# A change to a kernel

A Trainium2 kernel in raw Bass. Each change is traced through the code before it is run; then its result is given, and at the end why.

## The inputs

From the reference program:

~~~python
D_MODEL = 1024
BATCH = 1
SEQ = 128
DEPTH = 4
DEC_BATCH = 1
DEC_SEQ = 128
PAST_LEN = 128
GRID_W = 64
N_MIXERS = 3
N_DN = (DEPTH + 2) // 3
N_SC = (DEPTH + 1) // 3
N_NA = DEPTH // 3
N_DENSE = (DEPTH + 1) // 2
N_MOE = DEPTH // 2
DN_DK = 128
DN_DV = 128
DN_HEADS = D_MODEL // DN_DK
DN_CONV = 3
DN_CHUNK = 64
SC_CONV = 3
NA_HD = 64
NA_HEADS = D_MODEL // NA_HD
WIN_H = 8
WIN_W = 16
NA_QB = WIN_W
NA_KB = 2 * WIN_W
D_FF = 2816
N_EXPERTS = 8
TOP_K = 2
D_FF_EXPERT = 1408
EPS = 1e-6
NEG_INF = -1e30
kernel_name = "hybrid_diffusion_trunk_step"
~~~

The reference program's inputs, by name, type and shape:

~~~text
x_prompt: float32 [1, 128, 1024]
x_sample: float32 [1, 128, 1024]
state_dn: float32 [1, 2, 2, 8, 128, 128]
cache_na_k: float32 [1, 1, 16, 128, 64]
cache_na_v: float32 [1, 1, 16, 128, 64]
c: float32 [1, 1024]
c_ctx: float32 [1024]
ada_w: float32 [4, 1024, 6144]
ada_b: float32 [4, 6144]
norm_mix: float32 [4, 1024]
norm_ffn: float32 [4, 1024]
dn_w_in: float32 [2, 1024, 4096]
dn_w_ab: float32 [2, 1024, 32]
dn_conv: float32 [2, 3, 3072]
dn_a_log: float32 [2, 2, 8]
dn_dt_bias: float32 [2, 2, 8]
dn_norm: float32 [2, 128]
dn_w_out: float32 [2, 1024, 1024]
sc_w_in: float32 [1, 1024, 3072]
sc_conv: float32 [1, 3, 1024]
sc_w_out: float32 [1, 1024, 1024]
na_w_qkv: float32 [1, 1024, 3072]
na_q_norm: float32 [1, 64]
na_k_norm: float32 [1, 64]
na_rpb: float32 [1, 16, 15, 31]
na_w_out: float32 [1, 1024, 1024]
ff_w_gu: float32 [2, 1024, 5632]
ff_w_down: float32 [2, 2816, 1024]
moe_router: float32 [2, 1024, 8]
moe_w_gu: float32 [2, 8, 1024, 2816]
moe_w_down: float32 [2, 8, 1408, 1024]
~~~

## The kernel

This version passes the check below. Parts that the changes do not touch are left out, as marked.

~~~python
from contextlib import ExitStack
import numpy as np
import concourse.bass as bass
from concourse import mybir
ALU = mybir.AluOpType
ACT = mybir.ActivationFunctionType
AX = mybir.AxisListType
F32 = mybir.dt.float32
P = 128
DM = 1024
KC = DM // P
T = 128
NT = 2 * T
# ... lines 14 to 17 left out
DFF, DFE, NE, TOP_K = 2816, 1408, 8, 2
# ... lines 19 to 22 left out
SLOTS = 11
SLOT = 3072
# ... lines 25 to 27 left out
C_ID, C_ONE, C_TF, C_TB, C_BLK, C_NAM, C_LEV = 0, 128, 256, 384, 512, 640, 768
C_RK = C_LEV + LEV * 2 * P
NCONST = C_RK + NE * NE
def shape_constants():
# ... lines 32 to 47 left out
    c[:, C_RK:] = (np.arange(NE)[:, None] > np.arange(NE)[None, :]).reshape(-1)
    return c
# ... lines 50 to 56 stand in the diff
            for _ in range(n):
                while ptr in held:
                    ptr = (ptr + 1) % SLOTS
                landed[ptr] += 16 * dmas
                self.slot.append(ptr)
                self.before.append(holder[ptr])
                self.arrived.append(landed[ptr])
                holder[ptr] = ("unit", len(self.slot) - 1)
                ptr = (ptr + 1) % SLOTS
        for l in range(DEPTH):
            f = {}
            if KIND[l] != "sc":
# ... lines 69 to 75 stand in the diff
            if KIND[l] != "sc":
                for s in held:
                    holder[s] = ("scratch", k)
# ... lines 79 to 85 stand in the diff
def trunk(nc, a, outs):
    y_p, y_s, new_dn, new_k, new_v = outs
    with ExitStack() as ctx:
        def sb(name, shape):
            return ctx.enter_context(nc.sbuf_tensor(name, shape, F32))
        def sem(name):
            return ctx.enter_context(nc.semaphore(name))
        ring = sb("ring", [P, SLOTS, SLOT])
        xT = sb("xT", [P, KC, NT])
        hT = sb("hT", [P, KC, NT])
        cst = sb("cst", [P, NCONST])
        par = sb("par", [P, 9, P])
        mod = sb("mod", [P, 6 * KC, 2])
# ... lines 99 to 102 left out
        work = sb("work", [P, 10240])
        wab = sb("wab", [P, KC, 32])
        rout = sb("rout", [P, KC, NE])
        arow = sb("arow", [P, 32])
        sm = sb("sm", [P, 24, 32])
        ps = ctx.enter_context(nc.psum_tensor("ps", [P, 8, 512], F32))
        rpad = nc.dram_tensor("rpb_rows", (NH * 3, GRID_W * 127), F32, kind="Internal").ap()
        ident = cst[:, C_ID:C_ID + P]
        ones = cst[:, C_ONE:C_ONE + P]
        tri = [cst[:, C_TF:C_TF + P], cst[:, C_TB:C_TB + P]]
# ... lines 113 to 118 left out
        def wk(off, *dims):
            n = int(np.prod(dims))
            assert off + n <= 10240
            v = work[:, off:off + n]
            if len(dims) == 1:
                return v
            names = "abcd"[:len(dims)]
            return v.rearrange("p (%s) -> p %s" % (" ".join(names), " ".join(names)),
                               **dict(zip(names, dims)))
        def scratch(l, off, *dims):
# ... lines 129 to 136 left out
        mixT = wk(0, KC, NT)
        W1, W2, W3, W4 = 2048, 4096, 6144, 8192
        xtok = wk(0, 2, DM)
# ... lines 140 to 148 stand in the diff
        qT, kT, zT = wk(W1, KC, NT), wk(W2, KC, NT), wk(W3, KC, NT)
        vtok = wk(W4, H, 2, P)
        ktok = hT[:, 0:4, :].rearrange("p a b -> p (a b)").rearrange("p (h n) -> p h n", h=H)
# ... lines 152 to 154 left out
        slot_in = [sem(f"slot_in{i}") for i in range(SLOTS)]
        consts_in, x_in, par_in = sem("consts_in"), sem("x_in"), sem("par_in")
        small_in = sem("small_in")
        s0_in, ctx_in, rpb_in, rpb_rows, bias_in = (sem("s0_in"), sem("ctx_in"), sem("rpb_in"),
                                                    sem("rpb_rows"), sem("bias_in"))
        state_out = [sem("state_out0"), sem("state_out1")]
        kv_out, y_out = sem("kv_out"), sem("y_out")
# ... lines 162 to 183 stand in the diff
        SL0 = {0: 0, 3: 12}
        L20 = {0: 0, 2: 12, 3: 20}
# ... lines 186 to 192 stand in the diff
            return 3 if j >= 3 else {0: 2, 1: 2, 2: 5}[j]
        def nth(hd, k):
# ... lines 195 to 197 left out
        def sv(i, *dims):
            n = int(np.prod(dims))
            v = sm[:, i, 0:n]
            if len(dims) == 1:
                return v
            names = "abcd"[:len(dims)]
            return v.rearrange("p (%s) -> p %s" % (" ".join(names), " ".join(names)),
                               **dict(zip(names, dims)))
        DTB, EXPA, U_, BCP, MAX0, AU, EX, LN1, EB, G_, B1, BETA, GC, TG, EG, KD, NEG_EG, BKD = range(18)
        LG, CMB, MX4, GQ = 18, 19, 20, 21
# ... lines 208 to 225 left out
        def pair(t, w):
            return t[:, 2 * w:2 * w + 2, :].rearrange("p c n -> p (c n)")
        block = ctx.enter_context(nc.Block())
        @block.sync
        def _(sp):
# ... lines 231 to 241 stand in the diff
                    sp.wait_ge(kv_out, 32)
                else:
                    sp.wait_ge(d_mix, 4 if m == 0 else 12)
                    for out in state_out:
                        sp.wait_ge(out, 64 if m == 0 else 128)
            def panel(n, w, n0, width):
                slot_free(n)
# ... lines 249 to 260 stand in the diff
                    panel(f["ada"] + i, a["ada_w"][l], 384 * i, 384)
                w_in, w_out = {"dn": (a["dn_w_in"][l // 3], a["dn_w_out"][l // 3]),
# ... lines 263 to 268 left out
                    panel(f["out"] + i, w_out, 256 * i, 256)
                n0 = f["ffn"]
# ... lines 271 to 295 stand in the diff
            sp.wait_ge(y_out, 32)
        @block.gpsimd
        def _(po):
            def rows(k, r0, src):
                po.dma_start(prow[r0:r0 + src.shape[0], k, 0:src.shape[1]], src).then_inc(par_in, 16)
# ... lines 301 to 310 left out
            for half in range(2):
                for r, nm in enumerate(("na_q_norm", "na_k_norm")):
                    po.dma_start(prow[r:r + 1, 6, half * HD:(half + 1) * HD], a[nm]).then_inc(par_in, 16)
            rows(8, 0, a["c_ctx"].rearrange("(n p) -> n p", p=P))
            rows(8, 8, a["c"][0].rearrange("(n p) -> n p", p=P))
            def dn_small(j):
                po.dma_start(wab[:], a["dn_w_ab"][j].rearrange("(k p) n -> p k n", p=P)).then_inc(small_in, 16)
                po.dma_start(arow[0:1, 0:16], a["dn_a_log"][j:j + 1].rearrange("o d h -> o (d h)")) \
                    .then_inc(small_in, 16)
                po.dma_start(arow[0:1, 16:32], a["dn_dt_bias"][j:j + 1].rearrange("o d h -> o (d h)")) \
# ... lines 321 to 327 stand in the diff
                        .then_inc(s0_in, 16)
                for h in range(H):
                    po.wait_ge(a_o, H * i + h + 1)
# ... lines 331 to 333 left out
            po.memset(rpb_sb[0:48, :], 0.0).then_inc(o_z, 1)
            po.wait_ge(o_z, 1)
# ... lines 336 to 338 left out
            po.wait_ge(rpb_in, 16 * NH)
            po.dma_start(rpad.rearrange("r (c u) -> r c u", u=127),
# ... lines 341 to 347 stand in the diff
                    src = bass.AP(rpad.tensor, (r2 - r + 1) * GRID_W * 127 + 63,
# ... lines 349 to 355 stand in the diff
            po.wait_ge(d_vt, VT0[2] + 2)
            po.dma_start(new_v[0, 0].rearrange("h t d -> t h d"),
                         na_vtok[:, 0, :].rearrange("p (h d) -> p h d", h=NH)).then_inc(kv_out, 16)
            po.wait_ge(d_kt, KT0[2] + 2)
            po.dma_start(new_k[0, 0].rearrange("h t d -> t h d"),
                         ktok_na.rearrange("p (h d) -> p h d", h=NH)).then_inc(kv_out, 16)
            po.wait_ge(kv_out, 32)
            dn_small(1)
            dn_states(3)
            po.dma_start(rout[:], a["moe_router"][1].rearrange("(k p) n -> p k n", p=P)).then_inc(small_in, 16)
            for out in state_out:
                po.wait_ge(out, 8 * H * len(DN_LAYERS))
        @block.tensor
        def _(pe):
            def mm(out, lhsT, rhs, start=True, stop=True, **kw):
                return pe.matmul(out, lhsT, rhs, start=start, stop=stop, **kw)
            def arrive(n):
                pe.wait_ge(slot_in[PLAN.slot[n]], PLAN.arrived[n])
# ... lines 374 to 498 left out
                    def f(h, p, hd, X, Y, Z):
                        if lev == 0:
                            pe.wait_ge(d_qd, hd + 1)
                            pe.wait_ge(a_qe, hd + 1)
                        else:
                            pe.wait_ge(d_u, nth(hd, lev - 1))
                        for c, d, g in combos():
                            ins = pe.transpose(cols(X, c), UU(l, p)[:, c, :], ident)
                        ins.then_inc(p_t, 1)
                    return f
                def s_m(lev):
                    def f(h, p, hd, X, Y, Z):
                        pe.wait_ge(a_t, nth(hd, lev - 1))
                        for c, d, g in combos():
                            ins = mm(cols(X, c), AT(l, p)[:, c, :], TT(l, p)[:, c, :])
                        ins.then_inc(p_m, 1)
                    return f
                def s_mu(lev):
                    def f(h, p, hd, X, Y, Z):
                        pe.wait_ge(d_m, nth(hd, lev - 1))
                        for c, d, g in combos():
                            ins = mm(cols(Y, c), MM(l, p)[:, c, :], UU(l, p)[:, c, :])
                        ins.then_inc(p_mu, 1)
# ... lines 522 to 574 left out
            def attention(l):
# ... lines 576 to 639 left out
                for j in range(KC):
                    if j + 1 < KC:
# ... lines 642 to 669 stand in the diff
                    if not first or j >= 3:
                        pe.wait_ge(d_act, it * SLOTS + (c0 + j - last_in(j) + 1))
                    w = ring[:, PLAN.slot[n], 0:2 * KC * P].rearrange("p (v k n) -> p v k n", v=2, k=KC)
                    for v in range(2):
                        for k in range(KC):
                            if first and j == 0 and v == 0:
                                pe.wait_ge(d_h, 8 * (2 * l + 1) + k + 1)
                                pe.wait_ge(a_h, 8 * (2 * l + 1) + k + 1)
                            ins = mm(ps[:, FB[j % 3], v * NT:(v + 1) * NT], w[:, v, k, :], hT[:, k, :],
                                     k == 0, k == KC - 1)
# ... lines 680 to 687 stand in the diff
                                 act_s[:, j % 3, :], start and k % 2 == 0, stop, skip_group_check=True)
                    return ins.then_inc(unit_done, 1)
                gate_up(0, 0, True)
# ... lines 691 to 700 left out
            for l in range(DEPTH):
                ada(l)
                norm(2 * l)
# ... lines 704 to 710 stand in the diff
                    g, ch = m // 2, 4 * (m % 2) + c
                    ins = pe.transpose(ps[:, [0, 1, 6, 7][m], c * P:(c + 1) * P], xT[:, ch, g * P:(g + 1) * P], ident)
                ins.then_inc(p_fin, 1)
        @block.scalar
        def _(act):
            chained = [0]
            def link(ins):
                chained[0] += 1
                ins.then_inc(a_chain, 1)
                act.wait_ge(a_chain, chained[0])
            def f(out, in_, fn, **kw):
                return act.activation(out, in_, fn, **kw)
# ... lines 723 to 726 left out
            f(csil[:].rearrange("p g k -> p (g k)"), par[:, 8, 0:16], ACT.Silu).then_inc(a_pro, 1)
            def norm(s):
                for half in range(2):
                    if s > 0:
                        act.wait_ge(d_x, 4 * s - 2 + 2 * half)
                    else:
                        act.wait_ge(d_pro, 6)
                    f(hT[:, 4 * half:4 * half + 4, :], xT[:, 4 * half:4 * half + 4, :], ACT.Square).then_inc(a_sq, 1)
                act.wait_ge(p_ss, s + 1)
                link(f(rstd[:], ps[:, 7, 0:NT], ACT.Ln, scale=1.0 / DM, bias=eps[:, 0:1]))
                f(rstd[:], rstd[:], ACT.Exp, scale=-0.5).then_inc(a_rs, 1)
# ... lines 738 to 824 left out
            def attention(l):
                u = PLAN.first[l]["in"]
                dest = [pair(t, w) for t in (qT, kT, mixT) for w in range(4)]
                for w in range(12):
                    act.wait_ge(unit_done, u + w + 1)
                    f(dest[w], ps[:, w % 2, :], ACT.Copy).then_inc(a_pj, 1)
# ... lines 831 to 849 left out
                def after(j):
                    p = j % 2
                    act.wait_ge(p_pt, j + 1)
                    f(PT(p)[:, 0, :], ps[:, 4, 0:384], ACT.Copy).then_inc(a_pt, 1)
                    act.wait_ge(p_av, j + 1)
                    f(mixT[:, j, :], ps[:, 6 + p, 0:NT], ACT.Copy).then_inc(a_mix, 1)
                soft(0)
                for j in range(KC):
                    expo(j)
# ... lines 859 to 874 stand in the diff
                        act.wait_ge(d_act, it * SLOTS + (c0 + j - last_in(j) + 1))
# ... lines 876 to 889 stand in the diff
            def link(ins):
                chained[0] += 1
                ins.then_inc(d_chain, 1)
                dve.wait_ge(d_chain, chained[0])
            tt, ts, stt, cp = dve.tensor_tensor, dve.tensor_scalar, dve.scalar_tensor_tensor, dve.tensor_copy
            dve.memset(eps[:], EPS)
            for b in range(4):
                dve.wait_ge(p_pro, b + 1)
                cp(pair(xT, b), ps[:, 2 + b, :]).then_inc(d_pro, 1)
# ... lines 899 to 904 left out
            ts(sv(GQ, 2)[:, 0:1], ones[:, 0:1], float(HD) ** -0.5, None, ALU.mult).then_inc(d_pro, 2)
            def modulation(l):
                dve.wait_ge(d_x, 8 * l)
                for i in range(17):
                    if i < 16:
                        dve.wait_ge(unit_done, PLAN.first[l]["ada"] + i + 1)
                        if i >= 2:
                            dve.wait_ge(p_at, 16 * l + i - 1)
                        cp(ada_rows[:, i % 2, :], ps[:, i % 2, 0:384]).then_inc(d_ae, 1)
# ... lines 914 to 936 left out
            def residual(b, bank, col):
# ... lines 938 to 942 left out
                ins.then_inc(d_x, 1)
            def out_proj(l):
                for i in range(4):
                    dve.wait_ge(unit_done, PLAN.first[l]["out"] + i + 1)
# ... lines 947 to 953 left out
            def conv2(ys, xs, ws):
                def v(t):
                    return t.rearrange("p (g n) -> p g n", g=2)
                for tap, first in ((1, True), (0, False), (2, False)):
# ... lines 958 to 963 left out
                    if tap != 2:
                        link(ins)
                return ins
            def bc(x, d, n):
# ... lines 968 to 974 stand in the diff
                    ins = dve.memset(CB(l, b)[:, :, :, 129:130], 0.0)
                ins.then_inc(d_conv, 1)
# ... lines 977 to 990 left out
                ts(sv(MAX0, 32), sv(U_, 32), 0.0, None, ALU.max).then_inc(d_gate, 1)
                dve.wait_ge(rpb_rows, 16)
                for m in range(4):
                    dve.wait_ge(p_vt, VT0[l] + m + 1)
                    cp(vtok[:, 2 * m:2 * m + 2].rearrange("p h g n -> p (h g n)"), ps[:, 4 + m % 2, :]).then_inc(d_vt, 1)
                for w in range(8):
                    t = pair(qT if w < 4 else kT, w % 4)
                    dve.wait_ge(a_l2r, L20[l] + w + 1)
                    stt(t, t, float(P) ** -0.5 if w < 4 else 1.0, RS(l, w % 2), ALU.mult, ALU.mult).then_inc(d_l2, 1)
# ... lines 1000 to 1015 left out
                def col(k, d, g, h):
                    n = (2 * d + g) * H + h
                    return sv(k, 32)[:, n:n + 1]
# ... lines 1019 to 1050 left out
                    def f(h, p, hd, X, Y, Z):
                        dve.wait_ge(p_m, nth(hd, lev - 1))
                        halves(ps4(X), level(lev), MM(l, p), ALU.mult).then_inc(d_m, 1)
                    return f
                def s_u(lev):
                    def f(h, p, hd, X, Y, Z):
                        dve.wait_ge(p_mu, nth(hd, lev - 1))
                        tt(UU(l, p), UU(l, p), ps4(Y), ALU.subtract).then_inc(d_u, 1)
# ... lines 1059 to 1112 left out
            def attention(l):
# ... lines 1114 to 1122 left out
                for w in range(8):
                    t = pair(qT if w < 4 else kT, w % 4)
                    dve.wait_ge(a_l2r, L20[l] + w + 1)
                    stt(t, t, sv(GQ, 2)[:, 1:2] if w < 4 else par[:, 6, 1:2], RS(l, w % 2),
                        ALU.mult, ALU.mult).then_inc(d_l2, 1)
                for m in range(2):
                    dve.wait_ge(p_kt, KT0[l] + m + 1)
                    cp(ktok_na[:, 512 * m:512 * m + 512], ps[:, 4 + m, :]).then_inc(d_kt, 1)
                def local(j):
# ... lines 1132 to 1138 left out
                    mx = sv(MX4, 32)[:, 8 * p:8 * p + 4]
                    dve.tensor_reduce(mx[:, 0:2], SS(p)[:, :, 0:2 * P], AX.X, ALU.max)
                    link(dve.tensor_reduce(mx[:, 2:4], SS(p)[:, :, 2 * P:3 * P], AX.X, ALU.max))
                    ts(mx, mx, -1.0, None, ALU.mult).then_inc(d_max, 1)
# ... lines 1143 to 1153 left out
                for j in range(KC):
                    if j + 1 < KC:
                        local(j + 1)
# ... lines 1157 to 1167 stand in the diff
                tt(rk[:, 0], other, own, ALU.is_gt)
                link(tt(rk[:, 1], other, own, ALU.is_equal))
                lower = cst[:, C_RK:C_RK + 64].rearrange("p (e f) -> p e f", e=NE)
                for g in range(2):
# ... lines 1172 to 1204 stand in the diff
                    for j in range(SLOTS):
                        unit(it, j, False)
                dve.wait_ge(unit_done, PLAN.first[l]["ffn"] + SLOTS * revs)
                for b in range(4):
                    residual(b, 2 + b, 40)
            for l in range(DEPTH):
                modulation(l)
                norm(2 * l)
# ... lines 1213 to 1219 stand in the diff
_INS = ["x_prompt", "x_sample", "state_dn", "cache_na_k", "cache_na_v", "c", "c_ctx", "ada_w", "ada_b",
# ... lines 1221 to 1237 left out
~~~

## The check

Each version is built for the chip and then run in the instruction-level simulator with its race detector on. The run must end, and the outputs must be finite and agree with the reference within bounds. A version can fail by a data race, a semaphore race, a deadlock, NaN or inf, wrong values, a read of memory that it has not written, or a refusal by the build. The simulator fills memory that was never written with NaN and refuses most reads of bytes that still belong to an earlier tile.

## Change 1, to the kernel above

~~~diff
--- before.py
+++ after.py
@@ -50,7 +50,7 @@
 class Plan:
     def __init__(self):
         self.first, self.slot, self.before, self.arrived = [], [], [], []
-        self.scratch, self.scratch_before = {}, {}
+        self.scratch, self.scratch_before, self.moe_slot, self.moe_before = {}, {}, {}, {}
         holder, landed, ptr, held, k = [None] * SLOTS, [0] * SLOTS, 0, [], 0
         def add(n, dmas):
             nonlocal ptr
@@ -69,7 +69,9 @@
                 s0 = ptr if ptr + SCR <= SLOTS else 0
                 held = list(range(s0, s0 + SCR))
                 self.scratch[l] = s0
-                self.scratch_before[l] = max([holder[s][1] for s in held if holder[s]], default=None)
+                kinds = [holder[x] for x in held if holder[x]]
+                self.scratch_before[l] = ("moe" if any(k == "moe" for k, _ in kinds) else
+                                          max([m for _, m in kinds], default=None))
             for name, n, d in (("ada", 16, 1), ("in", {"dn": 16, "sc": 12, "na": 12}[KIND[l]], 1), ("out", 4, 1)):
                 f[name] = len(self.slot)
                 add(n, d)
@@ -79,7 +81,13 @@
                 k += 1
             held = []
             f["ffn"] = len(self.slot)
-            add(SLOTS * (2 if l % 2 == 0 else NE), 3)
+            if l % 2 == 0:
+                add(SLOTS * (DFF // DFE), 3)
+            else:
+                self.moe_slot[l] = [(ptr + j) % SLOTS for j in range(SLOTS)]
+                self.moe_before[l] = [holder[x] for x in self.moe_slot[l]]
+                for j, x in enumerate(self.moe_slot[l]):
+                    holder[x] = ("moe", j)
             self.first.append(f)
 PLAN = Plan()
 DN_LAYERS = [l for l in range(DEPTH) if KIND[l] == "dn"]
@@ -140,9 +148,18 @@
         prow = wk(2048, 9, P)
         gate_s = wk(W1, 3, NT)
         act_s = wk(W1 + 768, 3, NT)
-        rk = wk(W1 + 1536, 2, 2, NE * NE).rearrange("p a b (e f) -> p a b e f", e=NE)
-        comb_b = wk(W2, NE, NT)
         ada_rows = wk(W2, 2, 384)
+        h_tok = wk(0, 2, DM)
+        xg = wk(2048, KC, P)
+        y_sum = wk(3072, KC, NT)
+        y_e = wk(5120, DM)
+        G_sel, G_cmb = wk(6144, 2, P), wk(6400, 2, P)
+        S_cmb = wk(6656, NT)
+        mg_s, ma_s, ma_T = wk(6912, 2, P), wk(7168, 2, P), wk(7424, 2, P)
+        iota = wk(7680, P)
+        slotv, combv = wk(7808, 2, 2 * NE + 1), wk(7842, 2, 2 * NE + 1)
+        rk = wk(7876, 2, 2, NE * NE).rearrange("p a b (e f) -> p a b e f", e=NE)
+        rounds = wk(8132, 1).bitcast(mybir.dt.int32)
         sc_b, sc_c = wk(W1, 2, 2, NT), wk(W1 + 1024, 2, 2, NT)
         sc_cu = wk(W2, 2, 2, 2, 130)
         sc_y = wk(W3, 2, 2, NT)
@@ -162,22 +179,27 @@
         unit_done = sem("unit_done")
         p_pro, p_ss, p_gu, p_ab, p_at = (sem("p_" + n) for n in ("pro", "ss", "gu", "ab", "at"))
         d_ae, d_ar = sem("d_ae"), sem("d_ar")
-        p_l2, p_vt, p_kt, p_ct, p_rt, p_cb, p_fin = (sem("p_" + n) for n in ("l2", "vt", "kt", "ct", "rt", "cb", "fin"))
+        p_l2, p_vt, p_kt, p_ct, p_fin = (sem("p_" + n) for n in ("l2", "vt", "kt", "ct", "fin"))
         p_kk, p_m, p_mu, p_t, p_ks, p_y, p_z, p_tz, p_o = (
             sem("p_" + n) for n in ("kk", "m", "mu", "t", "ks", "y", "z", "tz", "o"))
         p_s, p_pt, p_av = sem("p_s"), sem("p_pt"), sem("p_av")
         d_chain, d_pro, d_mod, d_x, d_h, d_prod, d_act, d_mix, d_conv, d_l2, d_vt, d_kt, d_ct = (
             sem("d_" + n) for n in ("chain", "pro", "mod", "x", "h", "prod", "act", "mix", "conv", "l2",
                                     "vt", "kt", "ct"))
-        d_gate, d_lg, d_comb, d_fin = sem("d_gate"), sem("d_lg"), sem("d_comb"), sem("d_fin")
+        d_gate, d_fin = sem("d_gate"), sem("d_fin")
         d_dec, d_qd, d_m, d_u, d_r0, d_y, d_z, d_v = (
             sem("d_" + n) for n in ("dec", "qd", "m", "u", "r0", "y", "z", "v"))
         d_loc, d_max, d_p, d_pt = (sem("d_" + n) for n in ("loc", "max", "p", "pt"))
         a_chain, a_pro, a_sq, a_rs, a_h, a_pj, a_sl, a_silu, a_l2sq, a_l2r, a_gate = (
             sem("a_" + n) for n in ("chain", "pro", "sq", "rs", "h", "pj", "sl", "silu", "l2sq", "l2r", "gate"))
-        a_dec, a_qe, a_t, a_o, a_lg, a_cb = (sem("a_" + n) for n in ("dec", "qe", "t", "o", "lg", "cb"))
+        a_dec, a_qe, a_t, a_o = (sem("a_" + n) for n in ("dec", "qe", "t", "o"))
         a_cp, a_exp, a_pt, a_mix = (sem("a_" + n) for n in ("cp", "exp", "pt", "mix"))
         o_z = sem("o_z")
+        moe_in = [sem(f"moe_in{x}") for x in range(SLOTS)]
+        S = {n: sem(f"m_{n}") for n in
+             ("p_gu", "p_tr", "p_down", "p_sc", "p_st", "p_ga", "p_ht", "p_rt",
+              "a_silu", "a_at", "a_y", "a_s", "a_xg", "a_ht", "a_lg",
+              "d_act", "d_y", "d_sc", "d_gc", "d_g", "d_xg", "d_ht", "d_sel", "d_np", "d_lg")}
         ctx.enter_context(nc.allow_non_contiguous_dma("weight panels and small parameters"))
         IN_UNITS = {"dn": 16, "sc": 12, "na": 12}
         PJ0 = {0: 0, 1: 16, 2: 24, 3: 36}
@@ -186,7 +208,7 @@
         VT0, KT0 = {0: 0, 2: 4, 3: 8}, {0: 0, 2: 2, 3: 4}
         MIX0 = {0: 0, 1: 4, 3: 8}
         SMALL = {0: 48, 1: 64, 3: 112}
-        FFN0 = [0, 22, 110, 132]
+        FFN0 = {0: 0, 2: 22}
         FB = [0, 1, 7]
         ROWS = [64, 64, 64, 64, 73, 24, 2, 73, 16]
         def last_in(j):
@@ -231,11 +253,15 @@
             sp.dma_start(cst[:], a["consts"]).then_inc(consts_in, 16)
             sp.dma_start(xtok[:, 0, :], a["x_prompt"][0]).then_inc(x_in, 16)
             sp.dma_start(xtok[:, 1, :], a["x_sample"][0]).then_inc(x_in, 16)
+            done = [0]
             def slot_free(n):
                 if PLAN.before[n] is None:
                     return
-                kind, m = PLAN.before[n]
-                if kind == "unit":
+                free(*PLAN.before[n])
+            def free(kind, m):
+                if kind == "moe":
+                    sp.wait_ge(S["p_down"], done[0] * SLOTS + (m - SLOTS + 1))
+                elif kind == "unit":
                     sp.wait_ge(unit_done, m + 1)
                 elif m == 1:
                     sp.wait_ge(a_mix, KC)
@@ -249,12 +275,12 @@
                 dst = ring[:, PLAN.slot[n], 0:KC * width].rearrange("p (k n) -> p k n", k=KC)
                 sp.dma_start(dst, w[:, n0:n0 + width].rearrange("(k p) n -> p k n", p=P)) \
                     .then_inc(slot_in[PLAN.slot[n]], 16)
-            def ffn_unit(s, gate, up, down):
+            def ffn_unit(s, landed, gate, up, down):
                 g = ring[:, s, 0:KC * P].rearrange("p (k n) -> p k n", k=KC)
                 v = ring[:, s, KC * P:2 * KC * P].rearrange("p (k n) -> p k n", k=KC)
-                sp.dma_start(g, gate).then_inc(slot_in[s], 16)
-                sp.dma_start(v, up).then_inc(slot_in[s], 16)
-                sp.dma_start(ring[:, s, 2 * KC * P:SLOT], down).then_inc(slot_in[s], 16)
+                sp.dma_start(g, gate).then_inc(landed, 16)
+                sp.dma_start(v, up).then_inc(landed, 16)
+                sp.dma_start(ring[:, s, 2 * KC * P:SLOT], down).then_inc(landed, 16)
             for l in range(DEPTH):
                 f = PLAN.first[l]
                 for i in range(16):
@@ -271,25 +297,37 @@
                 def dense(it, j):
                     gu, dn = a["ff_w_gu"][l // 2], a["ff_w_down"][l // 2]
                     c = it * DFE + j * P
-                    ffn_unit(PLAN.slot[n0 + j],
+                    ffn_unit(PLAN.slot[n0 + j], slot_in[PLAN.slot[n0 + j]],
                              gu[:, bass.ds(c, P)].rearrange("(k p) n -> p k n", p=P),
                              gu[:, bass.ds(c + DFF, P)].rearrange("(k p) n -> p k n", p=P),
                              dn[bass.ds(c, P), :])
                 def expert(it, j):
                     gu, dn = a["moe_w_gu"][l // 2], a["moe_w_down"][l // 2]
-                    e = bass.ds(it, 1)
-                    ffn_unit(PLAN.slot[n0 + j],
+                    e, x = bass.ds(it, 1), PLAN.moe_slot[l][j]
+                    ffn_unit(x, moe_in[x],
                              gu[e, :, j * P:(j + 1) * P].rearrange("e (k p) n -> p (e k) n", p=P),
                              gu[e, :, DFE + j * P:DFE + (j + 1) * P].rearrange("e (k p) n -> p (e k) n", p=P),
                              dn[e, j * P:(j + 1) * P, :].rearrange("e p n -> (e p) n"))
-                unit = dense if l % 2 == 0 else expert
-                for j in range(SLOTS):
-                    slot_free(n0 + j)
-                    unit(0, j)
-                with sp.Fori(1, 2 if l % 2 == 0 else NE) as it:
+                if l % 2 == 0:
                     for j in range(SLOTS):
-                        sp.wait_ge(unit_done, it * SLOTS + (n0 + j - SLOTS + 1))
-                        unit(it, j)
+                        slot_free(n0 + j)
+                        dense(0, j)
+                    with sp.Fori(1, DFF // DFE) as it:
+                        for j in range(SLOTS):
+                            sp.wait_ge(unit_done, it * SLOTS + (n0 + j - SLOTS + 1))
+                            dense(it, j)
+                else:
+                    for j in range(SLOTS):
+                        if PLAN.moe_before[l][j]:
+                            free(*PLAN.moe_before[l][j])
+                        expert(0, j)
+                    sp.wait_ge(S["d_np"], l // 2 + 1)
+                    n_more = sp.value_load(rounds[0:1, 0:1], min_val=NE - 1, max_val=2 * NE - 1)
+                    with sp.Fori(0, n_more) as r:
+                        for j in range(SLOTS):
+                            sp.wait_ge(S["p_down"], (done[0] + r) * SLOTS + (j + 1))
+                            expert((r + 1) % NE, j)
+                    done[0] = sp.snap(done[0] + n_more + 1)
             sp.wait_ge(d_fin, 4)
             sp.dma_start(y_p[0], xtok[:, 0, :]).then_inc(y_out, 16)
             sp.dma_start(y_s[0], xtok[:, 1, :]).then_inc(y_out, 16)
@@ -321,7 +359,7 @@
                     .then_inc(small_in, 16)
             def dn_states(l):
                 i, j = DN_LAYERS.index(l), l // 3
-                if PLAN.scratch_before[l] is not None:
+                if isinstance(PLAN.scratch_before[l], int):
                     po.wait_ge(unit_done, PLAN.scratch_before[l] + 1)
                 for d in range(2):
                     po.dma_start(S0(l)[:, d], a["state_dn"][0, j, d].rearrange("h k v -> k h v")) \
@@ -341,7 +379,8 @@
                          rpb_sb[0:48, None, :].to_broadcast([48, GRID_W, 127])).then_inc(rpb_rows, 16)
             dn_states(0)
             po.dma_start(rout[:], a["moe_router"][0].rearrange("(k p) n -> p k n", p=P)).then_inc(small_in, 16)
-            po.wait_ge(d_mix, 8)
+            assert PLAN.scratch_before[2] == "moe"
+            po.wait_ge(d_x, 16)
             po.wait_ge(rpb_rows, 16)
             for r in range(2):
                 for r2 in range(2):
@@ -349,7 +388,6 @@
                                   [[126, GRID_W], [3 * GRID_W * 127, NH], [1, GRID_W]])
                     po.dma_start(na_bias[r * GRID_W:(r + 1) * GRID_W, :, r2 * GRID_W:(r2 + 1) * GRID_W],
                                  src).then_inc(bias_in, 16)
-            po.wait_ge(unit_done, PLAN.scratch_before[2] + 1)
             po.dma_start(kctok.rearrange("p (h d) -> p h d", h=NH),
                          a["cache_na_k"][0, 0].rearrange("h l d -> l h d")).then_inc(ctx_in, 16)
             po.dma_start(vctx, a["cache_na_v"][0, 0].rearrange("h l d -> l h d")).then_inc(ctx_in, 16)
@@ -642,28 +680,125 @@
                         scores(j + 1)
                     values(j)
                 pe.wait_ge(a_mix, KC)
-            def router(l):
-                i, s = l // 2, 2 * l + 1
+            done = [0]
+            def experts(l):
+                s, i, q0 = 2 * l + 1, l // 2, done[0]
                 pe.wait_ge(d_h, 8 * s + 8)
                 pe.wait_ge(a_h, 8 * s + 8)
                 pe.wait_ge(small_in, SMALL[l] + (16 if l == 3 else 0))
                 for g in range(2):
                     for k in range(KC):
-                        ins = mm(ps[:, 6, 8 * g:8 * g + 8], hT[:, k, g * P:(g + 1) * P], rout[:, k, :],
+                        ins = mm(ps[:, 2, 8 * g:8 * g + 8], hT[:, k, g * P:(g + 1) * P], rout[:, k, :],
                                  k == 0, k == KC - 1)
-                ins.then_inc(p_rt, 1)
-                pe.wait_ge(d_comb, i + 1)
-                for e in range(NE):
-                    for g in range(2):
-                        ins = mm(ps[:, 2 + e // 2, (e % 2) * NT + g * P:(e % 2) * NT + (g + 1) * P],
-                                 sv(CMB, 2, NE)[:, g, e:e + 1].to_broadcast([P, P]), ident)
-                    if e % 2 == 1:
-                        ins.then_inc(p_cb, 1)
+                ins.then_inc(S["p_rt"], 1)
+                for m in range(4):
+                    for c in range(4):
+                        g, k = m // 2, 4 * (m % 2) + c
+                        ins = pe.transpose(ps[:, 4 + m, c * P:(c + 1) * P], hT[:, k, g * P:(g + 1) * P], ident)
+                    ins.then_inc(S["p_ht"], 1)
+                pe.wait_ge(S["d_sel"], i + 1)
+                sel = sv(22, 2, NE)
+                mm(ps[:, 3, 0:8], tri[0], sel[:, 0, :])
+                mm(ps[:, 3, 8:16], tri[0], sel[:, 1, :], True, False)
+                mm(ps[:, 3, 8:16], ones, sel[:, 0, :], False, True)
+                mm(ps[:, 3, 16:24], ones, sel[:, 0, :], True, False)
+                mm(ps[:, 3, 16:24], ones, sel[:, 1, :], False, True)
+                mm(ps[:, 3, P:2 * P], ones, tri[0]).then_inc(S["p_rt"], 1)
+                pe.wait_ge(S["d_np"], i + 1)
+                n_more = pe.value_load(rounds[0:1, 0:1], min_val=NE - 1, max_val=2 * NE - 1)
+                def gather(half):
+                    for c in range(4):
+                        k = 4 * half + c
+                        for g in range(2):
+                            ins = mm(ps[:, 4 + half, c * P:(c + 1) * P], h_tok[:, g, k * P:(k + 1) * P],
+                                     G_sel[:, g, :], g == 0, g == 1)
+                    ins.then_inc(S["p_ga"], 1)
+                pe.wait_ge(S["a_ht"], 2 * i + 2)
+                pe.wait_ge(S["d_ht"], 2 * i + 2)
+                pe.wait_ge(S["d_g"], q0 + (i + 1))
+                gather(0)
+                gather(1)
+                def gate_up(q, j, first):
+                    x = PLAN.moe_slot[l][j]
+                    pe.wait_ge(moe_in[x], q * 48 + 48)
+                    if j == 0:
+                        pe.wait_ge(S["a_xg"], q + (i + 1))
+                        pe.wait_ge(S["d_xg"], q + (i + 1))
+                    if not first or j >= 2:
+                        pe.wait_ge(S["d_act"], q * SLOTS + (j - 1 if j >= 2 else -j))
+                    w = ring[:, x, 0:2 * KC * P].rearrange("p (v k n) -> p v k n", v=2, k=KC)
+                    for k in range(KC):
+                        ins = mm(ps[:, j % 2, 0:2 * P], xg[:, k, :], w[:, :, k, :], k == 0, k == KC - 1)
+                    ins.then_inc(S["p_gu"], 1)
+                def turn(q, j, first):
+                    pe.wait_ge(S["d_act"], q * SLOTS + (j + 1))
+                    if not first or j >= 2:
+                        pe.wait_ge(S["a_at"], q * SLOTS + (j - 1 if j >= 2 else -j))
+                    pe.transpose(ps[:, 6 + j % 2, 0:P], ma_s[:, j % 2, :], ident).then_inc(S["p_tr"], 1)
+                def down(q, j, first):
+                    pe.wait_ge(S["a_at"], q * SLOTS + (j + 1))
+                    if j == 0 and not first:
+                        pe.wait_ge(S["a_y"], q)
+                        pe.wait_ge(S["d_y"], q)
+                    w = ring[:, PLAN.moe_slot[l][j], 2 * KC * P:SLOT]
+                    for x in range(2):
+                        ins = mm(ps[:, 2 + x, :], ma_T[:, j % 2, :], w[:, 512 * x:512 * x + 512],
+                                 j == 0, j == SLOTS - 1)
+                    ins.then_inc(S["p_down"], 1)
+                def scatter(q, m):
+                    if m == 0:
+                        pe.wait_ge(S["a_y"], q + 1)
+                        pe.wait_ge(S["d_y"], q + 1)
+                        pe.wait_ge(S["a_s"], q + 1)
+                    if m >= 2:
+                        pe.wait_ge(S["d_sc"], q * 4 + (m - 1))
+                    for c in range(2):
+                        k = 2 * m + c
+                        ins = mm(ps[:, 4 + m % 2, c * NT:(c + 1) * NT], y_e[:, k * P:(k + 1) * P], S_cmb)
+                    ins.then_inc(S["p_sc"], 1)
+                def body(q, first):
+                    for j in range(SLOTS):
+                        gate_up(q, j, first)
+                        if j >= 1:
+                            turn(q, j - 1, first)
+                        elif not first:
+                            turn(q - 1, SLOTS - 1, False)
+                        if j >= 2:
+                            down(q, j - 2, first)
+                        elif not first:
+                            down(q - 1, SLOTS - 2 + j, False)
+                        if 3 <= j < 7 and not first:
+                            scatter(q - 1, j - 3)
+                        if j == 7:
+                            pe.wait_ge(S["d_gc"], q + 1)
+                            if not first:
+                                pe.wait_ge(S["d_sc"], q * 4 - 1)
+                            for g in range(2):
+                                ins = pe.transpose(ps[:, 4, g * P:(g + 1) * P], G_cmb[:, g, :], ident)
+                            ins.then_inc(S["p_st"], 1)
+                        if j == 8:
+                            pe.wait_ge(S["a_s"], q + 1)
+                            pe.wait_ge(S["d_g"], q + (i + 2))
+                            gather(0)
+                        if j == 9:
+                            if not first:
+                                pe.wait_ge(S["d_sc"], q * 4)
+                            gather(1)
+                body(q0, True)
+                with pe.Fori(0, n_more) as r:
+                    body(q0 + 1 + r, False)
+                last = pe.snap(q0 + n_more)
+                end = done[0] = pe.snap(last + 1)
+                turn(last, SLOTS - 1, False)
+                down(last, SLOTS - 2, False)
+                down(last, SLOTS - 1, False)
+                pe.wait_ge(S["a_xg"], end + (i + 1))
+                pe.wait_ge(S["d_xg"], end + (i + 1))
+                for m in range(4):
+                    scatter(last, m)
             def ffn(l):
                 n0, c0 = PLAN.first[l]["ffn"], FFN0[l]
-                revs = 2 if l % 2 == 0 else NE
-                if l % 2 == 1:
-                    router(l)
+                revs = DFF // DFE
                 def gate_up(it, j, first):
                     n = n0 + j
                     pe.wait_ge(slot_in[PLAN.slot[n]], it * 48 + PLAN.arrived[n])
@@ -680,8 +815,6 @@
                     ins.then_inc(p_gu, 1)
                 def down(it, j, start=False, stop=False):
                     pe.wait_ge(d_act, it * SLOTS + (c0 + j + 1))
-                    if start and l % 2 == 1:
-                        pe.wait_ge(a_cb, 4 * (l // 2 + 1))
                     w = ring[:, PLAN.slot[n0 + j], 2 * KC * P:SLOT]
                     for k in range(KC):
                         ins = mm(ps[:, 2 + k // 2, (k % 2) * NT:(k % 2 + 1) * NT], w[:, k * P:(k + 1) * P],
@@ -704,7 +837,7 @@
                 {"dn": deltanet, "sc": shortconv, "na": attention}[KIND[l]](l)
                 out_proj(l)
                 norm(2 * l + 1)
-                ffn(l)
+                (experts if l % 2 else ffn)(l)
             pe.wait_ge(d_x, 8 * DEPTH)
             for m in range(4):
                 for c in range(4):
@@ -859,16 +992,55 @@
                     if j + 1 < KC:
                         soft(j + 1)
                     after(j)
+            done = [0]
+            def experts(l):
+                i, q0 = l // 2, done[0]
+                act.wait_ge(S["d_lg"], i + 1)
+                f(sv(CMB, 16), sv(CMB, 16), ACT.Exp).then_inc(S["a_lg"], 1)
+                for m in range(0, 4, 2):
+                    act.wait_ge(S["p_ht"], 4 * i + m + 1)
+                    f(h_tok[:, m // 2, 0:512], ps[:, 4 + m, :], ACT.Copy).then_inc(S["a_ht"], 1)
+                def tokens(q, first):
+                    act.wait_ge(S["p_ga"], q * 2 + (2 * i + 1))
+                    if not first:
+                        act.wait_ge(S["p_gu"], q * SLOTS)
+                    f(xg[:, 0:4, :].rearrange("p k n -> p (k n)"), ps[:, 4, :], ACT.Copy).then_inc(S["a_xg"], 1)
+                def turned(q, j, first):
+                    act.wait_ge(S["p_tr"], q * SLOTS + (j + 1))
+                    if not first or j >= 2:
+                        act.wait_ge(S["p_down"], q * SLOTS + (j - 1 if j >= 2 else -j))
+                    f(ma_T[:, j % 2, :], ps[:, 6 + j % 2, 0:P], ACT.Copy).then_inc(S["a_at"], 1)
+                def output(q):
+                    act.wait_ge(S["p_down"], q * SLOTS + SLOTS)
+                    f(y_e[:, 0:512], ps[:, 2, :], ACT.Copy).then_inc(S["a_y"], 1)
+                def body(q, first):
+                    for j in range(SLOTS):
+                        act.wait_ge(S["p_gu"], q * SLOTS + (j + 1))
+                        if not first or j >= 2:
+                            act.wait_ge(S["d_act"], q * SLOTS + (j - 1 if j >= 2 else -j))
+                        f(mg_s[:, j % 2, :], ps[:, j % 2, 0:P], ACT.Silu).then_inc(S["a_silu"], 1)
+                        if j >= 1:
+                            turned(q, j - 1, first)
+                        elif not first:
+                            turned(q - 1, SLOTS - 1, False)
+                        if j == 1 and not first:
+                            output(q - 1)
+                        if j == 7:
+                            act.wait_ge(S["p_st"], q + 1)
+                            f(S_cmb, ps[:, 4, 0:NT], ACT.Copy).then_inc(S["a_s"], 1)
+                    tokens(q + 1, False)
+                tokens(q0, True)
+                act.wait_ge(S["d_np"], i + 1)
+                n_more = act.value_load(rounds[0:1, 0:1], min_val=NE - 1, max_val=2 * NE - 1)
+                body(q0, True)
+                with act.Fori(0, n_more) as r:
+                    body(q0 + 1 + r, False)
+                last = act.snap(q0 + n_more)
+                end = done[0] = act.snap(last + 1)
+                turned(last, SLOTS - 1, False)
+                output(last)
             def ffn(l):
-                c0, revs = FFN0[l], 2 if l % 2 == 0 else NE
-                if l % 2 == 1:
-                    i = l // 2
-                    act.wait_ge(d_lg, i + 1)
-                    f(sv(CMB, 16), sv(CMB, 16), ACT.Exp).then_inc(a_lg, 1)
-                    for b in range(4):
-                        act.wait_ge(p_cb, 4 * i + b + 1)
-                        f(comb_b[:, 2 * b:2 * b + 2, :].rearrange("p e n -> p (e n)"), ps[:, 2 + b, :],
-                          ACT.Copy).then_inc(a_cb, 1)
+                c0 = FFN0[l]
                 def unit(it, j, first):
                     act.wait_ge(p_gu, it * SLOTS + (c0 + j + 1))
                     if not first or j >= 3:
@@ -876,14 +1048,14 @@
                     f(gate_s[:, j % 3, :], ps[:, FB[j % 3], 0:NT], ACT.Silu).then_inc(a_silu, 1)
                 for j in range(SLOTS):
                     unit(0, j, True)
-                with act.Fori(1, revs) as it:
+                with act.Fori(1, DFF // DFE) as it:
                     for j in range(SLOTS):
                         unit(it, j, False)
             for l in range(DEPTH):
                 norm(2 * l)
                 {"dn": deltanet, "sc": shortconv, "na": attention}[KIND[l]](l)
                 norm(2 * l + 1)
-                ffn(l)
+                (experts if l % 2 else ffn)(l)
         @block.vector
         def _(dve):
             chained = [0]
@@ -968,7 +1140,7 @@
                 return x
             def deltanet(l):
                 i = DN_LAYERS.index(l)
-                if PLAN.scratch_before[l] is not None:
+                if isinstance(PLAN.scratch_before[l], int):
                     dve.wait_ge(unit_done, PLAN.scratch_before[l] + 1)
                 for b in range(2):
                     dve.memset(CB(l, b)[:, :, :, 0:1], 0.0)
@@ -1157,11 +1329,12 @@
                     weigh(j)
                     dve.wait_ge(p_pt, j + 1)
                     cp(PT(j % 2)[:, 1, :], ps[:, 5, 0:384]).then_inc(d_pt, 1)
+            done = [0]
             def routing(l):
                 i = l // 2
-                dve.wait_ge(p_rt, i + 1)
+                dve.wait_ge(S["p_rt"], 2 * i + 1)
                 lg, e = sv(LG, 2, NE), sv(CMB, 2, NE)
-                link(cp(sv(LG, 16), ps[:, 6, 0:16]))
+                link(cp(sv(LG, 16), ps[:, 2, 0:16]))
                 shape = [P, 2, NE, NE]
                 other = lg[:, :, None, :].to_broadcast(shape)
                 own = lg[:, :, :, None].to_broadcast(shape)
@@ -1172,33 +1345,109 @@
                     ins = tt(rk[:, 1, g], rk[:, 1, g], lower, ALU.mult)
                 link(ins)
                 link(tt(rk[:, 0], rk[:, 0], rk[:, 1], ALU.add))
-                rank, mx = sv(22, 16), sv(23, 4)
-                dve.tensor_reduce(rank, rk[:, 0].rearrange("p g e f -> p (g e) f"), AX.X, ALU.add)
+                sel, mx = sv(22, 16), sv(23, 4)
+                dve.tensor_reduce(sel, rk[:, 0].rearrange("p g e f -> p (g e) f"), AX.X, ALU.add)
                 link(dve.tensor_reduce(mx[:, 0:2], lg, AX.X, ALU.max))
-                link(ts(rank, rank, float(TOP_K), None, ALU.is_lt))
-                tt(e, lg, mx[:, 0:2, None].to_broadcast([P, 2, NE]), ALU.subtract).then_inc(d_lg, 1)
-                dve.wait_ge(a_lg, i + 1)
-                link(tt(sv(CMB, 16), sv(CMB, 16), rank, ALU.mult))
+                ts(sel, sel, float(TOP_K), None, ALU.is_lt).then_inc(S["d_sel"], 1)
+                dve.wait_ge(S["d_sel"], i + 1)
+                tt(e, lg, mx[:, 0:2, None].to_broadcast([P, 2, NE]), ALU.subtract).then_inc(S["d_lg"], 1)
+                dve.wait_ge(S["a_lg"], i + 1)
+                link(tt(sv(CMB, 16), sv(CMB, 16), sel, ALU.mult))
                 link(dve.tensor_reduce(mx[:, 2:4], e, AX.X, ALU.add))
                 link(dve.reciprocal(mx[:, 2:4], mx[:, 2:4]))
-                tt(e, e, mx[:, 2:4, None].to_broadcast([P, 2, NE]), ALU.mult).then_inc(d_comb, 1)
-                dve.wait_ge(a_cb, 4 * (i + 1))
+                link(dve.memset(combv, 0.0))
+                link(dve.memset(slotv, -1.0))
+                for half in range(2):
+                    c = slice(NE * half, NE * half + NE)
+                    tt(combv[:, :, c], e, mx[:, 2:4, None].to_broadcast([P, 2, NE]), ALU.mult)
+                dve.wait_ge(S["p_rt"], 2 * i + 2)
+                link(tt(slotv[:, :, 0:NE], ps[:, 3, 0:16].rearrange("p (g e) -> p g e", g=2),
+                        sv(22, 2, NE), ALU.mult))
+                link(ts(slotv[:, :, 0:NE], slotv[:, :, 0:NE], -1.0, None, ALU.add))
+                ts(slotv[:, :, NE:2 * NE], slotv[:, :, 0:NE], -float(P), None, ALU.add)
+                ts(iota, ps[:, 3, P:2 * P], -1.0, None, ALU.add)
+                link(dve.tensor_reduce(mx[:, 0:1], ps[:, 3, 16:24], AX.X, ALU.max))
+                link(ts(mx[:, 1:2], mx[:, 0:1], float(P), float(NE), ALU.is_gt, ALU.mult))
+                ts(rounds, mx[:, 1:2], float(NE - 1), None, ALU.add).then_inc(S["d_np"], 1)
+                dve.wait_ge(S["d_np"], i + 1)
+                for m in range(1, 4, 2):
+                    dve.wait_ge(S["p_ht"], 4 * i + m + 1)
+                    cp(h_tok[:, m // 2, 512:1024], ps[:, 4 + m, :]).then_inc(S["d_ht"], 1)
+            def experts(l):
+                i, q0 = l // 2, done[0]
+                routing(l)
+                def col(t, g, q):
+                    return t[:, g, q:q + 1] if isinstance(q, int) else t[:, g, bass.ds(q, 1)]
+                def chosen(q, r, first):
+                    if not first:
+                        dve.wait_ge(S["p_ga"], q * 2 + 2 * i)
+                    for g in range(2):
+                        ins = ts(G_sel[:, g, :], iota, col(slotv, g, r), None, ALU.is_equal)
+                    ins.then_inc(S["d_g"], 1)
+                def weighted(q, r, first):
+                    if not first:
+                        dve.wait_ge(S["p_st"], q)
+                    for g in range(2):
+                        ins = ts(G_cmb[:, g, :], iota, col(slotv, g, r), col(combv, g, r),
+                                 ALU.is_equal, ALU.mult)
+                    ins.then_inc(S["d_gc"], 1)
+                def tokens(q, first):
+                    dve.wait_ge(S["p_ga"], q * 2 + (2 * i + 2))
+                    if not first:
+                        dve.wait_ge(S["p_gu"], q * SLOTS)
+                    cp(xg[:, 4:8, :].rearrange("p k n -> p (k n)"), ps[:, 5, :]).then_inc(S["d_xg"], 1)
+                def output(q):
+                    dve.wait_ge(S["p_down"], q * SLOTS + SLOTS)
+                    cp(y_e[:, 512:1024], ps[:, 3, :]).then_inc(S["d_y"], 1)
+                def add_up(q, m):
+                    dve.wait_ge(S["p_sc"], q * 4 + (m + 1))
+                    t = pair(y_sum, m)
+                    tt(t, t, ps[:, 4 + m % 2, :], ALU.add).then_inc(S["d_sc"], 1)
+                def body(r, first):
+                    q = q0 + r
+                    for j in range(SLOTS):
+                        dve.wait_ge(S["a_silu"], q * SLOTS + (j + 1))
+                        if not first or j >= 2:
+                            dve.wait_ge(S["p_tr"], q * SLOTS + (j - 1 if j >= 2 else -j))
+                        tt(ma_s[:, j % 2, :], mg_s[:, j % 2, :], ps[:, j % 2, P:2 * P], ALU.mult) \
+                            .then_inc(S["d_act"], 1)
+                        if j == 1 and not first:
+                            output(q - 1)
+                        if 3 <= j < 7 and not first:
+                            add_up(q - 1, j - 3)
+                        if j == 5:
+                            weighted(q, r, first)
+                        if j == 6:
+                            chosen(q + 1, r + 1, False)
+                    tokens(q + 1, False)
+                chosen(q0, 0, True)
+                link(dve.memset(y_sum, 0.0))
+                tokens(q0, True)
+                n_more = dve.value_load(rounds[0:1, 0:1], min_val=NE - 1, max_val=2 * NE - 1)
+                body(0, True)
+                with dve.Fori(0, n_more) as r:
+                    body(r + 1, False)
+                last = dve.snap(q0 + n_more)
+                end = done[0] = dve.snap(last + 1)
+                output(last)
+                for m in range(4):
+                    add_up(last, m)
+                dve.wait_ge(S["d_sc"], end * 4)
+                for b in range(4):
+                    for k in (2 * b, 2 * b + 1):
+                        for g in range(2):
+                            t = slice(g * P, (g + 1) * P)
+                            ins = stt(xT[:, k, t], y_sum[:, k, t], mod[:, 40 + k, g:g + 1], xT[:, k, t],
+                                      ALU.mult, ALU.add)
+                    ins.then_inc(d_x, 1)
             def ffn(l):
-                c0, revs, moe = FFN0[l], 2 if l % 2 == 0 else NE, l % 2 == 1
-                if moe:
-                    routing(l)
-                    m0 = 4 + (0 if l == 1 else SLOTS * NE)
+                c0, revs = FFN0[l], DFF // DFE
                 def unit(it, j, first):
                     dve.wait_ge(a_silu, it * SLOTS + (c0 + j + 1))
                     if not first or j >= 3:
                         dve.wait_ge(unit_done, it * SLOTS + (PLAN.first[l]["ffn"] + j - last_in(j) + 1))
-                    ins = tt(act_s[:, j % 3, :], gate_s[:, j % 3, :], ps[:, FB[j % 3], NT:2 * NT], ALU.mult)
-                    if moe:
-                        ins.then_inc(d_prod, 1)
-                        dve.wait_ge(d_prod, it * SLOTS + (m0 + j + 1))
-                        cb = comb_b[:, bass.ds(it, 1), :].rearrange("p e n -> p (e n)")
-                        ins = tt(act_s[:, j % 3, :], act_s[:, j % 3, :], cb, ALU.mult)
-                    ins.then_inc(d_act, 1)
+                    tt(act_s[:, j % 3, :], gate_s[:, j % 3, :], ps[:, FB[j % 3], NT:2 * NT], ALU.mult) \
+                        .then_inc(d_act, 1)
                 for j in range(SLOTS):
                     unit(0, j, True)
                 with dve.Fori(1, revs) as it:
@@ -1213,7 +1462,7 @@
                 {"dn": deltanet, "sc": shortconv, "na": attention}[KIND[l]](l)
                 out_proj(l)
                 norm(2 * l + 1)
-                ffn(l)
+                (experts if l % 2 else ffn)(l)
             for m in range(4):
                 dve.wait_ge(p_fin, m + 1)
                 cp(xtok[:, m // 2, 512 * (m % 2):512 * (m % 2) + 512], ps[:, [0, 1, 6, 7][m], :]).then_inc(d_fin, 1)
~~~

### Trace

1. The diff in order, without judgement:
- `Plan`: MoE layers leave `add`; `moe_slot`, `moe_before` and holders `("moe", j)` appear; `scratch_before` can be `"moe"`.
- Work map: `comb_b` goes; `rk` moves; `h_tok`, `xg`, `y_sum`, `y_e`, `G_sel`, `G_cmb`, `S_cmb`, `mg_s`, `ma_s`, `ma_T`, `iota`, `slotv`, `combv`, `rounds` come.
- Semaphores: router ones go; `moe_in[11]` and 25 in `S` come; `FFN0` is {0:0, 2:22}.
- sync: `free`, `expert` on `moe_in`, a loop of `n_more` trips.
- gpsimd: `d_mix` 8 becomes `d_x` 16, and a `unit_done` wait goes.
- tensor, scalar, vector: `experts` replaces the MoE `ffn`.

2. Work map: `h_tok` 0-2048, `xg` to 3072, `y_sum` to 5120, `y_e` to 6144, `G_sel` to 6400, `G_cmb` to 6656, `S_cmb` to 6912, `mg_s` to 7168, `ma_s` to 7424, `ma_T` to 7680, `iota` to 7808, `slotv` 34 to 7842, `combv` to 7876, `rk` 256 to 8132, `rounds` 8132. No two overlap. `ada_rows` (4096-4864) lies on `y_sum`, but the next modulation waits `d_x` 8*l, after the last `stt`.

3. Plan. Layer 1 marks all eleven slots `("moe", j)`, so layer 2's scratch is `"moe"`. gpsimd then waits `d_x` 16 (8 per layer, layers 0 and 1), hence after every `p_down` of layer 1. Layer 2's dense units refill all slots, so layer 3's `scratch_before` is an int. For layer 2, `free("moe", m)` waits `done*11 + m - 10`; slot m's last `down` raises the count to `(done-1)*11 + m + 1`, the same number. `landed` counts only `slot_in`, since MoE uses `moe_in`. Dense `p_gu`, `a_silu` and `d_act` have 22 counts before layer 2, matching `FFN0[2]`.

4. Routing values. `slotv = prefix*sel - 1`, the upper eight columns subtract 128, column 16 stays -1. `iota` is the column sums of `tri[0]` minus 1, i.e. 0..127 if `tri[0]` is an inclusive triangle; its construction is left out. `rounds` is 7 or 15. Rounds run r = 0..7 or 0..15, expert `(r+1) % NE` for the next round, which fits column r. `chosen(q+1, r+1)` reaches column 8 or 16 at the end: 16 < 17, and column 8 is at most -1 when no count exceeds 128, so an empty selection results. Is `rounds` read before it is written? All four engines wait `d_np` first.

5. Routing banks. Logits go to 2, prefixes to 3, transposes to 4-7. ScalarE copies 4 and 6, VectorE 5 and 7, each after its `p_ht`. TensorE writes 4 and 5 again only after `a_ht` 2i+2, `d_ht` 2i+2 and `d_g`. Groups in bank 3 close one before the next opens, so the bit clearing of a whole bank by a first matmul, which the Trainium skill describes for PSUM, harms none. `down` holds banks 2 and 3 open over eleven units; no other matmul targets them meanwhile.

6. Gate banks: `gate_up(q,j)` at j=5 waits `d_act` 11q+4, so unit 3 has left bank 1. At j=0 it waits 11q (unit 10 of the last round, bank 0), at j=1 11q-1 (unit 9, bank 1). `turn` and `turned` use the same form on `a_at` and `p_down`; `ma_T[0]` for j=0 waits `p_down` 11q, thus `down(q-1,10)`.

7. Is there a cycle at the round boundary? TensorE issues gate(q,0), turn(q-1,10), down(q-1,9), gate(q,1), turn(q,0), down(q-1,10). ScalarE issues silu 0, turned(q-1,10), silu 1, turned(q,0), output. `down(q-1,10)` needs only turned(q-1,10); turned(q,0) needs that down. VectorE unit 0 needs turn(q-1,10), which precedes. `down(q,0)` at j=2 needs `a_y` and `d_y` q, which both engines give after their unit 1. The order is acyclic.

8. Gather: `p_ga` before layer i is 2q0+2i. The first gathers make 2q0+2i+2; tokens(q0) waits +1 and +2. Body q adds two, and tokens(q+1) waits 2(q+1)+2i+1 and +2. `chosen` waits 2(q+1)+2i, so the earlier reads of `G_sel` are over. `d_g` is q+i+2 at j=8, set at VectorE's j=6. `xg` is rewritten after `p_gu` 11(q+1). The counts carry to layer 3 through i and q0.

9. Banks 4 and 5 through a round: scatter(q-1) at j=3..6 follows `a_xg`/`d_xg` q+i+1 waited at j=0. Its m=2 waits `d_sc` 4(q-1)+1. The transpose at j=7 waits 4q-1 (m=2 left bank 4); gather(0) waits `a_s`; gather(1) waits 4q (m=3 left bank 5). The last scatter follows `a_xg` and `d_xg` end+i+1. Can the copy to `S_cmb` overtake scatter(q-1,3)? It waits `p_st` q+1, on a transpose issued after that scatter; the Trainium skill states that matmuls complete in program order.

10. `G_cmb` is rewritten after `p_st` q, `y_e` after `p_down` 11q+11, which follows the prior scatter. `y_sum` is zeroed with a link before the first add, and read after `d_sc` 4*end.

11. Ring: sync waits `p_down` (done+r)*11+j+1, the reader of slot j in round r, then loads; TensorE waits 48q+48 for three DMAs, the full count. Initial loads use `free` on the earlier unit or scratch holders, including `state_out` for layer 3.

12. Operands: the mathematics chains correctly: `xg` gives [slot, ff], the transpose [ff, slot], `down` [slot, dm], scatter [dm, token]. The moving operand `w[:, :, k, :]` is [P,2,128] against a flat 256-column output, equal in elements. `ts` has two [P,1] scalars of one dtype; `tt` reads one PSUM input. The int32 view takes 7.0 or 15.0 exactly. Whether the builder takes `%` in an index is not shown.

13. Weighing: no fault was found in counts, banks or bytes. The riskiest access is the reuse of bank 4 by scatter, transpose and gather; `pe.wait_ge(S["d_sc"], q * 4 - 1)` and the `a_s` wait close it. Remaining doubt lies with the left-out `tri` and builder rules. The forecast is a pass.

Verdict before the run: it passes the check (chance of passing: 77 in 100).

### Result

The version passed the check.

## Why change 1 passed

A near version failed with a data race:

~~~text
RaceCondition: Single-core race (core 0)
WRITE(work) without proper synchronization with prior op WRITE(work) that updates bias_in to 16, but this WRITE only waited on bias_in >= 0. The prior op is SDMA packets on SWDGE queue 0 (qPoolDynamic) engines 0,1,2,3,4,5,6,7,8,9,10,11,12,13,14,15 (#60 on engine 0).
Prior Instruction I-1147 :  PL DMACopy wait:S[rpb_rows]>=16 out=[dt.float32@work_set+6144:[[10240, 64], [128, 16], [1, 64]]] in=[dt.float32@rpb_rows_set+8191:[[126, 64], [24384, 16], [1, 64]]] queue=qPoolDynamic mode=Copy oob_is_err=True cce_op=AluOpType.bypass single_packet=False ant_dge_precooked=False  update:S[bias_in]+=16
[cut]
~~~

From that version to this one (the hunks that bear on the fault; 6 others are left out):

~~~diff
--- before.py
+++ after.py
@@ -380,5 +380,6 @@
             dn_states(0)
             po.dma_start(rout[:], a["moe_router"][0].rearrange("(k p) n -> p k n", p=P)).then_inc(small_in, 16)
-            po.wait_ge(d_mix, 8)
+            assert PLAN.scratch_before[2] == "moe"
+            po.wait_ge(d_x, 16)
             po.wait_ge(rpb_rows, 16)
             for r in range(2):
@@ -388,6 +389,4 @@
                     po.dma_start(na_bias[r * GRID_W:(r + 1) * GRID_W, :, r2 * GRID_W:(r2 + 1) * GRID_W],
                                  src).then_inc(bias_in, 16)
-            assert PLAN.scratch_before[2] == "moe"
-            po.wait_ge(d_x, 16)
             po.dma_start(kctok.rearrange("p (h d) -> p h d", h=NH),
                          a["cache_na_k"][0, 0].rearrange("h l d -> l h d")).then_inc(ctx_in, 16)
~~~

The fragile place is the `work` region from 6144 up. The attention bias of layer 2 is written there by DMA. The message gives `work_set+6144` with `[[10240, 64], [128, 16], [1, 64]]`: 64 of every 128 columns, the last block ending before 8128. The `r2 = 1` copies fill the other halves, up to 8192.

Change 1 puts MoE buffers in that range: `G_sel` at 6144, then `G_cmb`, `S_cmb`, `mg_s`, `ma_s`, `ma_T`, `iota`, `slotv`, `combv`, `rk` and `rounds` at 8132. In the kernel before it, the printed MoE buffers ended at 6144 (`comb_b`), so `po.wait_ge(d_mix, 8)` sufficed.

The near version kept that wait before the bias copies and placed `po.wait_ge(d_x, 16)` after them, so layer 1's experts could still write there. Its message names the bias DMA as prior op and a later `WRITE(work)` that waited on nothing of `bias_in`. That write is cut off; with the buffer offsets printed here, the first expert write that meets this DMA's bytes is `rk` in `routing`, before `G_sel`.

Here `po.wait_ge(d_x, 16)` stands before the copies. `d_x` reaches 16 only at layer 1's last residual, behind every expert read and write. The rule, from the code and the message: a DMA into reused bytes that another engine's instructions last used needs a wait that comes after that last user.

On a chip. No chip run of this version is shown, and a pass in the simulator leaves that open.

The trace in hindsight. The forecast was right, but the deciding order was only half seen. Step 3 notes that gpsimd "waits `d_x` 16" yet applies it to the ring scratch alone. Step 2 compares the new buffers with one another and `ada_rows`; `na_bias`, at 6144 by the message, is never set against them, though the moved wait stands right before its copies. Step 13 ranks bank 4 as riskiest and misses this one. The recounts hold: 25 semaphores, `rk` ending at 8132, `p_down` `done*11 + m - 10`, `d_act` 11q+4 at j=5. The pass settles the doubts on `tri` (step 4) and on `%` in an index (step 12). Step 11's `state_out` remark rests partly on left-out lines.

To carry over. When a change moves scratch buffers to new offsets of a shared work tensor, compare each offset with every DMA that prefetches a later layer's data there, and check that the DMA's wait comes after the last new user.
